# Expert dot products of the PEER layer read the token activations from PSUM copies made by the Scalar engine

A Trainium2 kernel in raw Bass, reviewed for correctness before it was run.

## The reference

~~~python
import math
import jax, jax.numpy as jnp
from jax import lax
import numpy as np
D_MODEL = 2048
BATCH = 1
SEQ = 256
DEPTH = 2
CHUNK = 64
N_A = DEPTH // 2
N_B = DEPTH - N_A
CONV_WIDTH = 31
SB_HEADS = 16
SB_HEAD_DIM = D_MODEL // SB_HEADS
Q_BLOCK = 128
PEER_HEADS = 8
N_KEYS = 128
N_EXPERTS = N_KEYS * N_KEYS
PEER_TOPK = 16
D_QUERY = 256
D_QHALF = D_QUERY // 2
TOKEN_BLOCK = 128
ALPHA = (2.0 * DEPTH) ** 0.25
DEEPNORM_BETA = (8.0 * DEPTH) ** -0.25
LN_EPS = 1e-5
kernel_name = "yoco_conformer_stickbreaking_peer"
def layer_norm(x, g, b):
    xf = x.astype(jnp.float32)
    mu = jnp.mean(xf, axis=-1, keepdims=True)
    var = jnp.mean(jnp.square(xf - mu), axis=-1, keepdims=True)
    y = (xf - mu) * lax.rsqrt(var + LN_EPS)
    return (y * g + b).astype(x.dtype)
def conformer_conv(x, w_in, b_in, w_dw, b_dw, ln_g, ln_b, w_out, b_out):
    h = x @ w_in + b_in
    a, gate = jnp.split(h, 2, axis=-1)
    h = a * jax.nn.sigmoid(gate)
    h = lax.conv_general_dilated(
        h, w_dw.astype(h.dtype), window_strides=(1,), padding=[(CONV_WIDTH - 1, 0)],
        dimension_numbers=("NWC", "WIO", "NWC"), feature_group_count=D_MODEL) + b_dw
    h = layer_norm(h, ln_g, ln_b)
    h = jax.nn.swish(h)
    return h @ w_out + b_out
def split_heads(t):
    b, s, _ = t.shape
    return t.reshape(b, s, SB_HEADS, SB_HEAD_DIM).transpose(0, 2, 1, 3)
def stick_breaking_attention(q, k, v):
    seq = q.shape[2]
    scale = SB_HEAD_DIM ** -0.5
    outs = []
    for blk in range(seq // Q_BLOCK):
        t0, t1 = blk * Q_BLOCK, (blk + 1) * Q_BLOCK
        qb = q[:, :, t0:t1]
        kb = k[:, :, :t1]
        vb = v[:, :, :t1]
        z = jnp.einsum("bhtd,bhsd->bhts", qb, kb,
                       preferred_element_type=jnp.float32) * scale
        t_idx = t0 + jnp.arange(Q_BLOCK)[:, None]
        s_idx = jnp.arange(t1)[None, :]
        mask = s_idx < t_idx
        log_one_minus = jnp.where(mask, jax.nn.log_sigmoid(-z), 0.0)
        log_rest = lax.cumsum(log_one_minus, axis=3, reverse=True) - log_one_minus
        att = jnp.where(mask, jnp.exp(jax.nn.log_sigmoid(z) + log_rest), 0.0)
        outs.append(jnp.einsum("bhts,bhsd->bhtd", att.astype(vb.dtype), vb))
    return jnp.concatenate(outs, axis=2)
def peer(x, w_q, sub_keys, u_tab, v_tab):
    b, s, d = x.shape
    n_tok = b * s
    xt = x.reshape(n_tok, d)
    q = (xt @ w_q).reshape(n_tok, PEER_HEADS, 2, D_QHALF)
    sc = jnp.einsum("thcd,hckd->thck", q, sub_keys,
                    preferred_element_type=jnp.float32)
    top_s, top_i = lax.top_k(sc, PEER_TOPK)
    cand_s = (top_s[:, :, 0, :, None] + top_s[:, :, 1, None, :]).reshape(
        n_tok, PEER_HEADS, PEER_TOPK * PEER_TOPK)
    cand_e = (top_i[:, :, 0, :, None] * N_KEYS + top_i[:, :, 1, None, :]).reshape(
        n_tok, PEER_HEADS, PEER_TOPK * PEER_TOPK)
    best_s, best_j = lax.top_k(cand_s, PEER_TOPK)
    experts = jnp.take_along_axis(cand_e, best_j, axis=-1)
    gates = jax.nn.softmax(best_s, axis=-1).astype(x.dtype)
    n_blk = n_tok // TOKEN_BLOCK
    def block_fn(args):
        xb, eb, gb = args
        u = u_tab[eb]
        h = jnp.einsum("thkd,td->thk", u, xb)
        coef = gb * jax.nn.gelu(h, approximate=False)
        return jnp.einsum("thk,thkd->td", coef, v_tab[eb])
    out = lax.map(block_fn, (xt.reshape(n_blk, TOKEN_BLOCK, d),
                             experts.reshape(n_blk, TOKEN_BLOCK, PEER_HEADS, PEER_TOPK),
                             gates.reshape(n_blk, TOKEN_BLOCK, PEER_HEADS, PEER_TOPK)))
    return out.reshape(b, s, d)
def setup_inputs(seed: int = 0) -> dict:
    key = jax.random.key(seed)
    ks = jax.random.split(key, 20)
    D = D_MODEL
    f32 = jnp.float32
    nrm = lambda k, shape, scale: jax.random.normal(k, shape, f32) * scale
    return {
        "x": jax.random.normal(ks[0], (BATCH, SEQ, D), f32),
        "conv_w_in": nrm(ks[1], (N_A, D, 2 * D), D ** -0.5),
        "conv_b_in": nrm(ks[2], (N_A, 2 * D), 0.02),
        "conv_w_dw": nrm(ks[3], (N_A, CONV_WIDTH, 1, D), CONV_WIDTH ** -0.5),
        "conv_b_dw": nrm(ks[4], (N_A, D), 0.02),
        "conv_ln_g": 1.0 + nrm(ks[5], (N_A, D), 0.02),
        "conv_ln_b": nrm(ks[6], (N_A, D), 0.02),
        "conv_w_out": nrm(ks[7], (N_A, D, D), D ** -0.5 * DEEPNORM_BETA),
        "conv_b_out": nrm(ks[8], (N_A, D), 0.02),
        "attn_w_kv": jnp.concatenate([
            nrm(ks[9], (D, D), D ** -0.5),
            nrm(ks[10], (D, D), D ** -0.5 * DEEPNORM_BETA)], axis=1),
        "attn_w_q": nrm(ks[11], (N_B, D, D), D ** -0.5),
        "attn_w_o": nrm(ks[12], (N_B, D, D), D ** -0.5 * DEEPNORM_BETA),
        "peer_w_q": nrm(ks[13], (DEPTH, D, PEER_HEADS * D_QUERY), D ** -0.5),
        "peer_sub_keys": nrm(ks[14], (DEPTH, PEER_HEADS, 2, N_KEYS, D_QHALF), D_QHALF ** -0.5),
        "peer_u": nrm(ks[15], (DEPTH, N_EXPERTS, D), D ** -0.5),
        "peer_v": nrm(ks[16], (DEPTH, N_EXPERTS, D), DEEPNORM_BETA),
        "ln_g": 1.0 + nrm(ks[17], (DEPTH, 2, D), 0.02),
        "ln_b": nrm(ks[18], (DEPTH, 2, D), 0.02),
    }
def reference(x, conv_w_in, conv_b_in, conv_w_dw, conv_b_dw, conv_ln_g, conv_ln_b,
              conv_w_out, conv_b_out, attn_w_kv, attn_w_q, attn_w_o,
              peer_w_q, peer_sub_keys, peer_u, peer_v, ln_g, ln_b):
    k_shared = None
    v_shared = None
    for i in range(DEPTH):
        if i < N_A:
            y = conformer_conv(x, conv_w_in[i], conv_b_in[i], conv_w_dw[i], conv_b_dw[i],
                               conv_ln_g[i], conv_ln_b[i], conv_w_out[i], conv_b_out[i])
        else:
            j = i - N_A
            q = split_heads(x @ attn_w_q[j])
            o = stick_breaking_attention(q, k_shared, v_shared)
            b, _, s, _ = o.shape
            y = o.transpose(0, 2, 1, 3).reshape(b, s, D_MODEL) @ attn_w_o[j]
        x = layer_norm(ALPHA * x + y, ln_g[i, 0], ln_b[i, 0])
        x = layer_norm(ALPHA * x + peer(x, peer_w_q[i], peer_sub_keys[i], peer_u[i], peer_v[i]),
                       ln_g[i, 1], ln_b[i, 1])
        if i == N_A - 1:
            kv = x @ attn_w_kv
            k_part, v_part = jnp.split(kv, 2, axis=-1)
            k_shared = split_heads(k_part)
            v_shared = split_heads(v_part)
    return x
_drawn_inputs = setup_inputs
def setup_inputs(seed=0):
    import zlib
    import numpy as np
    out = dict(_drawn_inputs(seed))
    spreads = {}
    factors = {}
    for name, (base, spread) in spreads.items():
        noise = np.random.default_rng([zlib.crc32(name.encode()), seed]).standard_normal(out[name].shape)
        drawn = base * np.exp(spread * noise) if base else spread * noise
        out[name] = __import__('jax').numpy.asarray(drawn.astype(out[name].dtype))
    for name, factor in factors.items():
        out[name] = (out[name] * factor).astype(out[name].dtype)
    return out
~~~

## The kernel before

This version passed the check below.

Parts that the change does not touch are left out, as marked.

~~~python
from contextlib import ExitStack
import concourse.bass as bass
from concourse import mybir
F32 = mybir.dt.float32
F32R = mybir.dt.float32r
U32 = mybir.dt.uint32
ALU = mybir.AluOpType
ACT = mybir.ActivationFunctionType
AX_X = mybir.AxisListType.X
P = 128
LN_EPS = 1e-5
TOPK = 16
RING = 4
U_RING = 8
G_RING = 6
D_RING = 4
BATCH = 4
FIRST_ADDS = 16
LN_STEPS = 13
LN_HEAD = 9
HEAD_STEPS = 31
PART_LOGITS = 1
PART_INDEX = 15
PART_STEPS = 18
PILOT = 4
CONV_ORDER = (0, 1, 2, 3, 4, 5, 6, 7, 9, 10, 11, 8, 13, 14, 12, 15)
CH_DIVIDED = (7, 9, 11, 13)
EARLY_HEADS = 5
def build(nc, x, conv_w_in, conv_b_in, conv_w_dw, conv_b_dw, conv_ln_g, conv_ln_b, conv_w_out, conv_b_out,
          attn_w_kv, attn_w_q, attn_w_o, peer_w_q, peer_sub_keys, peer_u, peer_v, ln_g, ln_b, out):
    _, S, D = x.shape
    KC = D // P
    TB = S // P
    W = conv_w_dw.shape[1]
    PAD = W - 1
    HEADS = D // P
    LAYERS, PH, _, NKEY, DQ = peer_sub_keys.shape
    HC = PH * 2
    NEXP = peer_u.shape[1]
    SLOTS = PH * TOPK
    GROUPS = SLOTS // U_RING
    HALF = D // 2
    TILES = TB * SLOTS
    BATCHES = P // BATCH
    ALPHA = (2.0 * LAYERS) ** 0.25
    SCALE = float(P) ** -0.5
    def head_at(h):
        return HEAD_STEPS * h + (PART_STEPS if h >= EARLY_HEADS else 0)
    def part_at(tb, half):
        n = 2 * tb + half
        return HEAD_STEPS * (PH if n else EARLY_HEADS) + PART_STEPS * n
    Q = D // 512
    PANELS = 8
    assert TB == 2 and KC == 16 and Q == 4 and NKEY == P and DQ == P and HC == KC
    P_OUT, P_WQ = 2 * PANELS, [3 * PANELS, 8 * PANELS]
    P_K, P_V, P_Q, P_O = 4 * PANELS, 5 * PANELS, 6 * PANELS, 7 * PANELS
    HALVES = 2 * PANELS
    def first_half(n):
        return 2 * (n - P_OUT)
    IN_HALVES = 2 * P_OUT
    U_OUT, U_WQ = first_half(P_OUT), [first_half(n) for n in P_WQ]
    U_K, U_V, U_Q, U_O = first_half(P_K), first_half(P_V), first_half(P_Q), first_half(P_O)
    TOKEN_MAJOR = (range(U_OUT, U_OUT + HALVES), range(U_V, U_V + HALVES), range(U_O, U_O + HALVES))
    with ExitStack() as ctx:
        def sb(name, shape, dt=F32):
            return ctx.enter_context(nc.sbuf_tensor(name, shape, dt))
        def sem(name):
            return ctx.enter_context(nc.semaphore(name))
        ps = ctx.enter_context(nc.psum_tensor("ps", [P, 8, 512], F32))
        x_tok = sb("x_tok", [P, TB, D])
        ln_rows_at = nc.sbuf_base
        ln_rows = sb("ln_rows", [P, 2, D])
# ... lines 73 to 84 left out
        NB_IN = 2 * KC
# ... lines 86 to 117 left out
        def view(at, *shape):
# ... lines 119 to 122 left out
            if len(shape) == 2:
                return v.rearrange("p (a b) -> p a b", a=shape[0])
            if len(shape) == 3:
                return v.rearrange("p (a b c) -> p a b c", a=shape[0], b=shape[1])
            return v
        conv = view(0, KC, S)
        squares = view(4096, KC, S)
# ... lines 130 to 161 left out
        AW = S + P
# ... lines 163 to 169 left out
        g_row = [sem(f"g_row{i}") for i in range(G_RING)]
        v_all = [sem(f"v_all{i}") for i in range(D_RING)]
        v_last = [sem(f"v_last{i}") for i in range(2)]
        vec_t, vec_taken = sem("vec_t"), sem("vec_taken")
        xt_ready, xt_taken = sem("xt_ready"), sem("xt_taken")
        first_sum = sem("first_sum")
        bank_sum = sem("bank_sum")
        x_split = sem("x_split")
        conv_split, o_split = sem("conv_split"), sem("o_split")
        w_rounded, w_split = sem("w_rounded"), sem("w_split")
        proj = sem("proj")
        chunk_taken = sem("chunk_taken")
        sig_ready = sem("sig_ready")
        glu_done = sem("glu_done")
        conv_steps = sem("conv_steps")
        ch_stat, ch_steps, ch_act = sem("ch_stat"), sem("ch_steps"), sem("ch_act")
        pool_free = sem("pool_free")
        pool_fed = sem("pool_fed")
        pool_steps = sem("pool_steps")
        shifted, squared = sem("shifted"), sem("squared")
        ln_steps = [sem(f"ln_steps{i}") for i in range(4)]
        ln_act = [sem(f"ln_act{i}") for i in range(4)]
        sk_ready, sk_taken = sem("sk_ready"), sem("sk_taken")
        score_ready = sem("score_ready")
        score_taken = sem("score_taken")
        route = [sem(f"route{i}") for i in range(LAYERS)]
        route_exp = sem("route_exp")
        index_copied, pool_tick = sem("index_copied"), sem("pool_tick")
        u_used = sem("u_used")
        g_used, d_used = sem("g_used"), sem("d_used")
        gelu_done, coef_done = sem("gelu_done"), sem("coef_done")
        slot_ready, slot_taken = sem("slot_ready"), sem("slot_taken")
        hot_made, hot_steps, hot_ready = sem("hot_made"), sem("hot_steps"), sem("hot_ready")
        mix_ready, mix_taken = sem("mix_ready"), sem("mix_taken")
        x_scaled, dense_sum = sem("x_scaled"), sem("dense_sum")
        act_tick = sem("act_tick")
        v_taken = sem("v_taken")
        z_ready, rest_ready, o_ready = sem("z_ready"), sem("rest_ready"), sem("o_ready")
        z_abs, z_soft, z_logit, att_masked = sem("z_abs"), sem("z_soft"), sem("z_logit"), sem("att_masked")
        z_copied, z_log, att_exp, o_copied = sem("z_copied"), sem("z_log"), sem("att_exp"), sem("o_copied")
        u_tab = peer_u.rearrange("l e d -> (l e) d")
        v_tab = peer_v.rearrange("l e (c d) -> (l e c) d", c=2)
        def panel_chan(slot):
            return ring[:, slot, :].rearrange("p (c n) -> p c n", c=KC)
        def panel_tok(slot):
            return ring[:, slot, :].rearrange("p (c n) -> p c n", c=2)
        def landed(n):
            if n < P_OUT:
                return n // RING + 1
            return P_OUT // RING + (n - P_OUT) // 2 + 1
        def raw_half(u):
            slot, m = (u // 2) % 2, u % 2
            if any(u in r for r in TOKEN_MAJOR):
                return panel_tok(slot)[:, m, :]
            return panel_chan(slot)[:, :, m * P:(m + 1) * P]
        def half_as(buf, u):
            v = buf[:, u % 2, :]
            return v if any(u in r for r in TOKEN_MAJOR) else v.rearrange("p (c n) -> p c n", c=KC)
        def buffer_free(u):
            return max(IN_HALVES, IN_HALVES + u - 1)
        def u_tile(s):
            return ring[:, s // 2, (s % 2) * D:(s % 2 + 1) * D]
        def add_tile(k):
            if k < 4:
                return work[:, 16384 + k * HALF:16384 + (k + 1) * HALF]
            return more_add[:, k - 4, :]
        def dense_bank(tb, q):
            return Q + (Q // 2) * tb + q - Q // 2
        def wait_shifted(eng, k):
            if k < KC // 2:
                eng.wait_ge(shifted, k + 1)
            elif k % 4 == 0:
                eng.wait_ge(pool_free, 1 + k // 4 + 1)
            else:
                eng.wait_ge(shifted, KC // 2 + (3 * (k // 4 - 2) + k % 4))
        block = ctx.enter_context(nc.Block())
        @block.sync
        def _(sp):
            for tb in range(TB):
                sp.dma_start(x_tok[:, tb, :], x[0, tb * P:(tb + 1) * P, :]).then_inc(x_loaded, 16)
            def by_columns(w):
                return w.rearrange("(c p) n -> p c n", p=P)
            def load_chan(w, n, col):
                sp.dma_start(panel_chan(n % RING), by_columns(w)[:, :, col:col + 256]).then_inc(panel[n % RING], 16)
            def load_rows(n):
                if n and n % 2 == 0:
                    sp.wait_ge(ln_steps[n - 1], TB * LN_STEPS)
                for i, w in enumerate((ln_g, ln_b)):
                    sp.dma_start(ln_rows[:, i, :], w[n // 2, n % 2:n % 2 + 1, :].partition_broadcast(P)) \
                      .then_inc(rows_loaded, 16)
            def load_keys(layer):
                sp.dma_start(sk_raw, peer_sub_keys[layer].rearrange("h c k d -> k (h c) d")).then_inc(sk_loaded, 16)
            sp.dma_start(vec_raw[0:NB_IN, :], conv_b_in.rearrange("l (r p) -> (l r) p", p=P)).then_inc(vec_loaded, 16)
            for i, w in enumerate((conv_b_dw, conv_ln_g, conv_ln_b)):
                at = NB_IN + i * KC
                sp.dma_start(vec_raw[at:at + KC, :], w.rearrange("l (r p) -> (l r) p", p=P)).then_inc(vec_loaded, 16)
            taps_by_row = conv_w_dw.rearrange("l w o (c p) -> (l w o c) p", p=P)
            RT = W * KC // 4
            sp.dma_start(taps_raw[0:RT, :, :], taps_by_row.rearrange("(r q) p -> q r p", q=RT)).then_inc(vec_loaded, 16)
            w_in = conv_w_in[0]
            for n in range(RING):
                load_chan(w_in, n, (n % 2) * D + (n // 2) * 256)
            load_rows(0)
# ... lines 273 to 328 left out
            for tb in range(TB):
                for half in range(2):
                    sp.wait_ge(ln_steps[3], LN_STEPS * tb + LN_HEAD + 2 * half + 2)
                    cols = slice(half * (D // 2), (half + 1) * (D // 2))
                    sp.dma_start(out[0, tb * P:(tb + 1) * P, cols], x_tok[:, tb, cols]).then_inc(stored, 16)
            sp.wait_ge(stored, 16 * TB * 2)
        @block.gpsimd
        def _(pool):
# ... lines 337 to 350 left out
            STEPS = 2 * W - 1
            pool.sem_inc(pool_free, 1)
            pool.memset(pool_pad[:, 0:PAD], 0.0).then_inc(pool_steps, STEPS)
            def product(w):
                return pool.tensor_scalar(pool_prod[:, w % 3, :], pool_pad[:, w:w + S], pool_tap[:, w:w + 1], None, ALU.mult)
            def convolve(first, last):
                with pool.Fori(first, last) as i:
# ... lines 358 to 388 left out
            for layer in range(LAYERS):
# ... lines 390 to 392 left out
                for tb in range(TB):
                    if tb == 0:
                        pool.wait_ge(w_split, U_WQ[layer] + HALVES)
                    for part in range(2):
# ... lines 397 to 400 left out
                        def gather(first, last, opening):
                            with pool.Fori(first, last) as i:
                                for half in range(2):
# ... lines 404 to 408 left out
                                    for s in range(U_RING):
# ... lines 410 to 413 left out
                                        pool.indirect_dma_start(
                                            u_tile(s), None, u_tab,
                                            bass.IndirectOffsetOnAxis(ap=index_now[:, half, s:s + 1], axis=0)).then_inc(u_row[s], 16)
                        if tb == 0 and part == 0:
# ... lines 418 to 440 left out
        def _(pe):
            pe.sem_inc(d_used, D_RING)
            def turn_x(n):
                for tb in range(TB):
                    if n == 0 and tb == 0:
                        pe.wait_ge(x_loaded, 16 * TB)
                    for j in range(KC // 4):
                        if n:
                            pe.wait_ge(ln_steps[n - 1], LN_STEPS * tb + LN_HEAD + j + 1)
                        for c in range(4):
                            mm = pe.transpose(ps[:, Q * tb + j, c * P:(c + 1) * P],
                                              x_tok[:, tb, (4 * j + c) * P:(4 * j + c + 1) * P], ident[:, :])
                        mm.then_inc(xt_ready, 1)
            def passes(k, u, hi, lo, cols, x_cols):
# ... lines 455 to 467 left out
            def split_tok(u0, hi, lo, ready, add):
                def multiply(k, tb):
                    for q in range(Q):
                        if k == KC - 1 and q:
                            mm.then_inc(bank_sum, 1)
                        for t, (w, xx) in enumerate(passes(k, u0 + k, hi, lo, None, slice(tb * P, (tb + 1) * P))):
                            mm = pe.matmul(ps[:, Q * tb + q, :], xx, w[:, q * 512:(q + 1) * 512],
                                           start=(not add and k == 0 and t == 0), stop=(k == KC - 1 and t == 2),
                                           skip_group_check=True)
                    return mm
                for k in range(KC):
                    pe.wait_ge(w_split, u0 + k + 1)
# ... lines 480 to 486 left out
            def residual(tb, q):
                return pe.matmul(ps[:, Q * tb + q, :], alpha_ident[:, :], x_tok[:, tb, q * 512:(q + 1) * 512],
                                 start=True, stop=True, skip_group_check=True)
            pe.wait_ge(consts, 9)
# ... lines 491 to 495 left out
            RT = W * KC // 4
# ... lines 497 to 538 left out
            pe.wait_ge(ch_steps, 2)
            residual_bias(1, 3)
            pe.wait_ge(ch_steps, 4)
            residual_bias(1, 2)
            split_tok(U_OUT, x_hi, conv_lo, lambda k: pe.wait_ge(conv_split, k + 1), True)
            def peer(layer):
                turn_x(1 + 2 * layer)
                pe.wait_ge(sk_loaded, 16 * (layer + 1))
                for j in range(HC // 4):
                    pe.wait_ge(x_split, 16 * layer + j + 1)
                    for c in range(4):
                        mm = pe.transpose(ps[:, j, c * P:(c + 1) * P], sk_raw[:, 4 * j + c, :], ident[:, :])
                    mm.then_inc(sk_ready, 1)
                pe.wait_ge(x_split, 16 * layer + 8)
                pe.wait_ge(sk_taken, 4 * (layer + 1))
                with pe.Fori(0, PANELS // RING) as i:
                    for s in range(RING):
                        for m in range(2):
                            j = 2 * s + m
                            pe.wait_ge(w_split, i * 8 + (U_WQ[layer] + j + 1))
                            pe.wait_ge(score_taken, i * 8 + (HC * layer + j + 1))
                            multiply_chan(U_WQ[layer] + j, j)
                        for m in range(2):
                            j = 2 * s + m
                            pe.wait_ge(chunk_taken, i * 8 + (8 + 48 * layer + j + 1))
                            for tb in range(TB):
                                mm = pe.matmul(ps[:, j, S + tb * P:S + (tb + 1) * P], q_now[:, j, tb * P:(tb + 1) * P],
                                               sk_t[:, bass.ds(i * 8 + j, 1), :].rearrange("p a b -> p (a b)"),
                                               start=True, stop=True)
                            mm.then_inc(score_ready, 1)
                pe.wait_ge(score_taken, 8 + HC * (layer + 1))
                def turn_slots(tb):
                    pe.wait_ge(route[layer], part_at(tb, 1) + PART_INDEX)
                    n = layer * TB + tb
                    if n:
                        pe.wait_ge(slot_taken, n)
                    for c in range(2):
                        pe.transpose(ps[:, 2, c * P:(c + 1) * P], row_e[:, tb, c, :], ident[:, :])
                    pe.wait_ge(coef_done, n + 1)
                    pe.transpose(ps[:, 2, 2 * P:3 * P], coef[:, tb, :], ident[:, :]).then_inc(slot_ready, 1)
                def mix_slots(tb):
                    at = (layer * TB + tb) * BATCHES
                    with pe.Fori(0, BATCHES // 2) as i:
                        for b in range(2):
                            pe.wait_ge(hot_ready, i * 2 + (at + b + 1))
                            pe.wait_ge(mix_taken, i * 2 + (at + b + 1))
                            for k in range(BATCH):
                                mm = pe.matmul(ps[:, b, k * P:(k + 1) * P], hot_2[:, b, k, :], hot_1[:, b, k, :], start=True, stop=True)
                            mm.then_inc(mix_ready, 1)
                for tb in range(TB):
                    turn_slots(tb)
                    mix_slots(tb)
                for tb in range(TB):
                    for q in range(Q // 2, Q):
                        pe.matmul(ps[:, dense_bank(tb, q), :], alpha_ident[:, :], x_tok[:, tb, q * 512:(q + 1) * 512],
                                  start=True, stop=True, skip_group_check=True)
                def weigh(row, tile):
                    for tb in range(TB):
                        for q in range(Q // 2, Q):
                            mm = pe.matmul(ps[:, dense_bank(tb, q), :], mix[tb][:, row, :], tile[:, q * 512 - HALF:(q + 1) * 512 - HALF],
                                           start=False, stop=True, skip_group_check=True)
                    return mm
                full = NKEY // D_RING - 1
                pe.wait_ge(mix_taken, 2 + BATCHES * TB * (layer + 1))
                for i in range(full):
                    for k in range(D_RING):
                        pe.wait_ge(v_all[k], (layer * full + i + 1) * 16)
                        weigh(i * D_RING + k, all_v[:, k, :]).then_inc(d_used, 1)
                for k in range(D_RING):
                    pe.wait_ge(v_last[k % 2], (2 * layer + k // 2 + 1) * 16)
                    mm = weigh(full * D_RING + k, last_v[:, k % 2, :]).then_inc(d_used, 1)
            peer(0)
            turn_x(2)
            pe.wait_ge(x_split, 16)
            split_chan(U_K, 16)
# ... lines 614 to 661 left out
        def _(act):
# ... lines 663 to 665 left out
            def take_x(n):
                for b in range(8):
# ... lines 668 to 670 left out
                    act.activation(to[:, 4 * j:4 * j + 4, tb * P:(tb + 1) * P],
                                   ps[:, b, :].rearrange("p (a b) -> p a b", a=4), ACT.Copy).then_inc(xt_taken, 1)
            def norm(n, tb):
                if tb == 0 or n % 2:
# ... lines 675 to 678 left out
            def round_half(u):
# ... lines 680 to 682 left out
                act.wait_ge(proj, buffer_free(u))
                act.activation(half_as(w_hi, u), raw_half(u), ACT.Copy).then_inc(w_rounded, 1)
            def exp_of(layer, tb, half):
                act.wait_ge(route[layer], part_at(tb, half) + PART_LOGITS)
# ... lines 687 to 689 left out
            act.wait_ge(vec_t, 1)
            act.activation(vec[:, :], ps[:, 6, 0:NB_IN + 3 * KC], ACT.Copy).then_inc(vec_taken, 1)
            act.wait_ge(vec_t, 2)
            act.activation(taps[:, :], ps[:, 7, 0:W * KC], ACT.Copy).then_inc(vec_taken, 1)
            act.wait_ge(vec_taken, 2)
            with act.Fori(0, KC // 4) as i:
# ... lines 696 to 715 left out
            def swish(k):
                act.wait_ge(ch_steps, CH_DIVIDED[k // 4])
                act.activation(conv[:, k, :], conv[:, k, :], ACT.Silu, scale=vec[:, NB_IN + KC + k:NB_IN + KC + k + 1],
                               bias=vec[:, NB_IN + 2 * KC + k:NB_IN + 2 * KC + k + 1]).then_inc(ch_act, 1)
                act.wait_ge(ch_act, 2 * k + 2)
                act.activation(x_hi[:, k, :], conv[:, k, :], ACT.Copy).then_inc(ch_act, 1)
            for k in range(4):
                swish(k)
            for u in range(2, HALVES):
                round_half(U_OUT + u)
                if u + 2 < KC:
                    swish(u + 2)
            def peer(layer):
                norm(2 * layer, 0)
                for u in range(2):
                    round_half(U_WQ[layer] + u)
                norm(2 * layer, 1)
                take_x(1 + 2 * layer)
                for j in range(4):
                    act.wait_ge(sk_ready, 4 * layer + j + 1)
                    act.activation(sk_t[:, 4 * j:4 * j + 4, :], ps[:, j, :].rearrange("p (a b) -> p a b", a=4),
                                   ACT.Copy).then_inc(sk_taken, 1)
                for c in range(0, HC, 2):
                    for m in range(c, c + 2):
                        act.wait_ge(proj, 2 * P_WQ[layer] + m + 1)
                        if m >= 8:
                            act.wait_ge(score_ready, HC * layer + m - 7)
                        act.activation(q_now[:, m % 8, :], ps[:, m % 8, 0:S], ACT.Copy).then_inc(chunk_taken, 1)
                        if m + 2 < HALVES:
                            round_half(U_WQ[layer] + m + 2)
                    for m in range(c, c + 2):
                        act.wait_ge(score_ready, HC * layer + m + 1)
                        act.activation(score[:, :, m * NKEY:(m + 1) * NKEY],
                                       ps[:, m % 8, S:2 * S].rearrange("p (t k) -> p t k", t=TB), ACT.Copy).then_inc(score_taken, 1)
                    if c == 2 * EARLY_HEADS:
                        exp_of(layer, 0, 0)
                def take_slots(tb):
                    n = layer * TB + tb
                    act.wait_ge(u_used, U_RING + (n + 1) * SLOTS)
                    act.activation(coef[:, tb, :], coef[:, tb, :], ACT.Gelu).then_inc(gelu_done, 1)
                    act.wait_ge(slot_ready, n + 1)
                    act.activation(by_slot[:, tb, :, :], ps[:, 2, 0:3 * P].rearrange("p (a b) -> p a b", a=3), ACT.Copy) \
                       .then_inc(slot_taken, 1)
                def take_mix(tb, i, b):
                    at = (layer * TB + tb) * BATCHES
                    act.wait_ge(mix_ready, i * 2 + (at + b + 1))
                    act.activation(mix[tb][:, :, bass.ds(i * (2 * BATCH) + b * BATCH, BATCH)],
                                   ps[:, b, :].rearrange("p (k a) -> p a k", k=BATCH), ACT.Copy).then_inc(mix_taken, 1)
                def weigh_hot(tb, i, b):
                    for k in range(BATCH):
                        last = act.activation(hot_1[:, b, k, :], hot_1[:, b, k, :], ACT.Copy,
                                              scale=by_slot[:, tb, 2, bass.ds(i * (2 * BATCH) + (b * BATCH + k), 1)])
                    last.then_inc(hot_ready, 1)
                exp_of(layer, 0, 1)
                for half in range(2):
                    exp_of(layer, 1, half)
                act.wait_ge(route[layer], part_at(1, 1) + PART_STEPS)
                take_slots(0)
                act.wait_ge(slot_taken, layer * TB + 1)
                at = layer * TB * BATCHES
                made = layer * BATCHES * (2 * BATCH + 2)
                with act.Fori(0, BATCHES // 2) as i:
                    for b in range(2):
                        act.wait_ge(mix_ready, i * 2 + (at + b))
                        act.sem_inc(act_tick, 1)
                        steps = 2 * BATCH + 2
                        for c, hot_c in enumerate((hot_1, hot_2)):
                            for k in range(BATCH):
                                act.activation(hot_c[:, b, k, :], iota_f[:, :], ACT.Abs, scale=-1.0,
                                               bias=by_slot[:, 0, c, bass.ds(i * (2 * BATCH) + (b * BATCH + k), 1)]).then_inc(hot_steps, 1)
                        act.wait_ge(hot_steps, i * (2 * steps) + (made + b * steps + 2 * BATCH))
                        for hot_c in (hot_1, hot_2):
                            act.activation(hot_c[:, b, :, :], hot_c[:, b, :, :], ACT.Relu, scale=-1.0, bias=1.0).then_inc(hot_steps, 1)
# ... lines 789 to 809 left out
            for u in range(U_K + 2, U_Q + 2):
                round_half(u)
                c = u - 2
                if c < U_V:
                    act.wait_ge(proj, IN_HALVES + c + 1)
                    act.activation(k_t[:, c - U_K, :], ps[:, c % 8, 0:S], ACT.Copy).then_inc(chunk_taken, 1)
                elif c == U_Q - 1:
                    act.wait_ge(first_sum, 2)
                    for b in range(8):
                        if b == Q:
                            act.wait_ge(proj, 2 * P_Q)
                        act.activation(v_tok[:, b // Q, (b % Q) * 512:(b % Q + 1) * 512], ps[:, b, :], ACT.Copy).then_inc(v_taken, 1)
            act.preload_act_table_set("natural_log_exp_and_others")
            for t in range(-1, HEADS + 3):
                if t + 3 < HEADS + 2:
                    round_half(U_Q + t + 3)
                if t + 1 < HEADS:
                    h = t + 1
                    act.wait_ge(proj, IN_HALVES + U_Q + h + 1)
                    act.activation(q_t[:, h, :], ps[:, 6 + h % 2, 0:S], ACT.Copy, scale=SCALE).then_inc(chunk_taken, 1)
                if 0 <= t - 2 < HEADS:
                    h = t - 2
                    act.wait_ge(z_logit, h + 1)
                    act.activation(att[:, h % 5, :], att[:, h % 5, :], ACT.Exp).then_inc(att_exp, 1)
                if 0 <= t - 3:
                    h = t - 3
                    act.wait_ge(o_ready, h + 1)
                    act.activation(o_hi[:, h, :], ps[:, 4 + h % 2, 0:S], ACT.Copy).then_inc(o_copied, 1)
                if 0 <= t < HEADS:
                    h = t
# ... lines 840 to 843 left out
                if t + 1 < HEADS:
                    h = t + 1
                    act.wait_ge(z_ready, h + 1)
                    if h >= 5:
                        act.wait_ge(o_ready, h - 4)
                    act.activation(att[:, h % 5, :], ps[:, h % 2, 0:AW], ACT.Copy).then_inc(z_copied, 1)
            for u in range(2, HALVES):
                round_half(U_O + u)
            peer(1)
        @block.vector
        def _(dve):
# ... lines 855 to 860 left out
            STEPS = W + 1
# ... lines 862 to 945 left out
            def norm(n, tb, wait_bank):
                mixed = n % 2 == 0
                def sums(q):
                    if mixed:
                        return ps[:, Q * tb + q, :]
                    if q < Q // 2:
                        return x_tok[:, tb, q * 512:(q + 1) * 512]
                    return ps[:, dense_bank(tb, q), :]
                at = LN_STEPS * tb
                for q in range(Q):
# ... lines 956 to 962 left out
                for c in range(2):
# ... lines 964 to 966 left out
                    elif c == 0:
                        of = x_tok[:, tb, cols]
                    else:
                        of = ps[:, dense_bank(tb, 2):dense_bank(tb, 2) + 2, :].rearrange("p a b -> p (a b)")
                    dve.scalar_tensor_tensor(out=x_tok[:, tb, cols], in0=of, scalar=mv[:, tb, 0:1], in1=ln_rows[:, 0, cols],
                                             op0=ALU.subtract, op1=ALU.mult).then_inc(ln_steps[n], 1)
                dve.wait_ge(ln_act[n], tb + 1)
                dve.reciprocal(lnv[:, tb, 2:3], lnv[:, tb, 1:2]).then_inc(ln_steps[n], 1)
                dve.wait_ge(ln_steps[n], at + LN_HEAD)
                for q in range(Q):
                    cols = slice(q * 512, (q + 1) * 512)
                    dve.scalar_tensor_tensor(out=x_tok[:, tb, cols], in0=x_tok[:, tb, cols], scalar=lnv[:, tb, 2:3],
                                             in1=ln_rows[:, 1, cols], op0=ALU.mult, op1=ALU.add).then_inc(ln_steps[n], 1)
            def top16(values, indices, table, rows, at, done):
# ... lines 981 to 1007 left out
            def route_part(layer, tb, half):
                done = route[layer]
                at = part_at(tb, half)
                HH, HS = PH // 2, SLOTS // 2
# ... lines 1012 to 1038 left out
                dve.wait_ge(done, at + 13)
                dve.tensor_scalar(index[:, tb, slots], row_f[:, 0, slots], float(layer * NEXP), None, ALU.add).then_inc(done, 1)
                dve.tensor_scalar(index_v[:, tb, slots], row_f[:, 0, slots], 2.0, float(2 * layer * NEXP), ALU.mult, ALU.add).then_inc(done, 1)
                dve.wait_ge(route_exp, 2 * TB * layer + 2 * tb + half + 1)
                dve.tensor_reduce(gsum[:, 0, heads], logits[:, heads, :], AX_X, ALU.add).then_inc(done, 1)
                dve.wait_ge(done, at + 16)
                dve.reciprocal(gsum[:, 1, heads], gsum[:, 0, heads]).then_inc(done, 1)
                dve.wait_ge(done, at + 17)
                dve.tensor_tensor(out=gate[:, tb, slots].rearrange("p (h k) -> p h k", k=TOPK), in0=logits[:, heads, :],
                                  in1=gsum[:, 1, heads].unsqueeze(2).to_broadcast([P, HH, TOPK]), op=ALU.mult).then_inc(done, 1)
                dve.wait_ge(done, at + 18)
            def x_low(n):
                for b in range(8):
                    tb, j = b // Q, b % Q
                    dve.wait_ge(xt_taken, 8 * n + b + 1)
                    part = (slice(None), slice(4 * j, 4 * j + 4), slice(tb * P, (tb + 1) * P))
                    dve.tensor_tensor(out=x_lo[part], in0=ps[:, b, :].rearrange("p (a b) -> p a b", a=4),
                                      in1=x_hi[part].bitcast(F32), op=ALU.subtract).then_inc(x_split, 1)
            def peer(layer):
                def sublayer_sum(tb, q):
                    if q < Q - 1:
                        dve.wait_ge(bank_sum, ((Q - 1) * TB) * 2 * layer + (Q - 1) * tb + q + 1)
                    elif tb == 0:
                        dve.wait_ge(first_sum, 2 * layer + 1)
                    else:
                        dve.wait_ge(proj, 2 * P_WQ[layer])
                def mixer_sum(tb, q):
                    if q == 0:
                        dve.wait_ge(g_used, G_RING + (layer + 1) * TILES - 1 + tb)
                    if q == Q // 2:
                        dve.wait_ge(d_used, D_RING + (layer + 1) * NKEY)
                for tb in range(TB):
                    norm(2 * layer, tb, lambda q: sublayer_sum(tb, q))
                x_low(1 + 2 * layer)
                def dot(tb, s, landed_at, slot):
                    dve.wait_ge(u_row[s], landed_at)
                    dve.scalar_tensor_tensor(out=u_tile(s), in0=u_tile(s), scalar=1.0, in1=x_tok[:, tb, :],
                                             op0=ALU.mult, op1=ALU.mult, accum_out=coef[:, tb, slot]).then_inc(u_used, 1)
                def dots(tb, first, last):
                    base = (layer * TB + tb) * GROUPS
                    with dve.Fori(first, last) as i:
                        for s in range(U_RING):
                            dot(tb, s, i * 16 + (base + 1) * 16, bass.ds(i * U_RING + s, 1))
                def opening_dots(first, last):
                    for s in range(first, last):
                        dot(0, s, (layer * TB * GROUPS + 1) * 16, slice(s, s + 1))
                def weights(tb):
                    dve.wait_ge(gelu_done, layer * TB + tb + 1)
                    dve.tensor_tensor(out=coef[:, tb, :], in0=coef[:, tb, :], in1=gate[:, tb, :], op=ALU.mult).then_inc(coef_done, 1)
                def add(k, tb, n, slot):
                    dve.wait_ge(g_row[k], n[0])
                    dve.wait_ge(g_used, n[1])
                    dve.scalar_tensor_tensor(out=x_tok[:, tb, 0:HALF], in0=add_tile(k), scalar=coef[:, tb, slot], in1=x_tok[:, tb, 0:HALF],
                                             op0=ALU.mult, op1=ALU.add).then_inc(g_used, 1)
                for h in range(PH):
                    if h == EARLY_HEADS:
                        route_part(layer, 0, 0)
                    if h == PH - 1:
                        opening_dots(0, RING)
                    route_head(layer, h)
                route_part(layer, 0, 1)
                opening_dots(RING, U_RING)
                dots(0, 1, GROUPS // 2)
                route_part(layer, 1, 0)
                dots(0, GROUPS // 2, GROUPS)
                route_part(layer, 1, 1)
                dots(1, 0, 1)
                weights(0)
                dots(1, 1, GROUPS)
                weights(1)
                for tb in range(TB):
                    dve.tensor_scalar(x_tok[:, tb, 0:HALF], x_tok[:, tb, 0:HALF], ALPHA, None, ALU.mult).then_inc(x_scaled, 1)
                uses = [-(-(TILES - k) // G_RING) for k in range(G_RING)]
                dve.wait_ge(slot_taken, layer * TB + 2)
                dve.wait_ge(x_scaled, (layer + 1) * TB)
                at = (layer * TB + 1) * BATCHES
                for b in range(BATCHES):
                    dve.wait_ge(mix_ready, at + b - 1)
                    for c, hot_c in enumerate((hot_1, hot_2)):
                        dve.tensor_tensor(out=hot_c[:, b % 2, :, :], in0=iota_f[:, :].unsqueeze(1).to_broadcast([P, BATCH, P]),
                                          in1=by_slot[:, 1, c, b * BATCH:(b + 1) * BATCH].unsqueeze(2).to_broadcast([P, BATCH, P]),
                                          op=ALU.is_equal).then_inc(hot_made, 1)
                    if b % 2:
                        n = b // 2
                        add(n % G_RING, n % TB, ((layer * uses[n % G_RING] + n // G_RING + 1) * 16, G_RING + layer * TILES + n - 1),
                            slice(n // TB, n // TB + 1))
                with dve.Fori(0, (TILES - FIRST_ADDS) // G_RING) as i:
                    for m in range(G_RING):
                        n = FIRST_ADDS + m
                        k = n % G_RING
                        add(k, n % TB, (i * 16 + (layer * uses[k] + n // G_RING + 1) * 16, i * G_RING + (G_RING + layer * TILES + n - 1)),
                            bass.ds(i * (G_RING // TB) + n // TB, 1))
                for tb in range(TB):
                    norm(2 * layer + 1, tb, lambda q: mixer_sum(tb, q))
            peer(0)
            dve.wait_ge(w_split, U_K)
            split_half(U_K)
            x_low(2)
            for u in range(U_K + 1, U_Q + 2):
                split_half(u)
            for t in range(-1, HEADS + 3):
                if t + 3 < HEADS + 2:
                    split_half(U_Q + t + 3)
# ... lines 1142 to 1179 left out
_INS = ["x", "conv_w_in", "conv_b_in", "conv_w_dw", "conv_b_dw", "conv_ln_g", "conv_ln_b", "conv_w_out", "conv_b_out",
        "attn_w_kv", "attn_w_q", "attn_w_o", "peer_w_q", "peer_sub_keys", "peer_u", "peer_v", "ln_g", "ln_b"]
def kernel(**inputs):
# ... lines 1183 to 1187 left out
    for name in _INS:
        a = np.ascontiguousarray(inputs[name])
        arrays[f"in_{name}"] = a
        args.append(nc.dram_tensor(f"in_{name}", a.shape, mybir.dt.from_np(a.dtype), kind="ExternalInput").ap())
    out = nc.dram_tensor("out_dram", inputs["x"].shape, F32, kind="ExternalOutput").ap()
    build(nc, *args, out)
    r = run_bass_kernel_spmd(nc, [arrays], core_ids=[0])
    return r.results[0]["out_dram"]
~~~

## The change

Each dot of a gathered expert row with its token reads two SBUF streams on the Vector engine, the row tile and `x_tok`. The change has the Scalar engine copy each token block of `x_tok` into four PSUM banks that are idle once the scores have been taken, and the dots then read that operand from PSUM. Block 0 uses banks 0-3 and block 1 uses banks 4-7, announced through the new semaphore `x_copied`. The slot transposes in bank 2 move behind `coef_done`, so that they come after the dots that still need that bank.

~~~diff
--- before.py
+++ after.py
@@ -202,8 +202,9 @@
         hot_made, hot_steps, hot_ready = sem("hot_made"), sem("hot_steps"), sem("hot_ready")
         mix_ready, mix_taken = sem("mix_ready"), sem("mix_taken")
         x_scaled, dense_sum = sem("x_scaled"), sem("dense_sum")
         act_tick = sem("act_tick")
+        x_copied = sem("x_copied")
         v_taken = sem("v_taken")
         z_ready, rest_ready, o_ready = sem("z_ready"), sem("rest_ready"), sem("o_ready")
         z_abs, z_soft, z_logit, att_masked = sem("z_abs"), sem("z_soft"), sem("z_logit"), sem("att_masked")
         z_copied, z_log, att_exp, o_copied = sem("z_copied"), sem("z_log"), sem("att_exp"), sem("o_copied")
@@ -232,8 +233,10 @@
         def add_tile(k):
             if k < 4:
                 return work[:, 16384 + k * HALF:16384 + (k + 1) * HALF]
             return more_add[:, k - 4, :]
+        def x_dots(tb):
+            return ps[:, Q * tb:Q * tb + Q, :].rearrange("p a b -> p (a b)")
         def dense_bank(tb, q):
             return Q + (Q // 2) * tb + q - Q // 2
         def wait_shifted(eng, k):
             if k < KC // 2:
@@ -571,11 +574,11 @@
                     pe.wait_ge(route[layer], part_at(tb, 1) + PART_INDEX)
                     n = layer * TB + tb
                     if n:
                         pe.wait_ge(slot_taken, n)
+                    pe.wait_ge(coef_done, n + 1)
                     for c in range(2):
                         pe.transpose(ps[:, 2, c * P:(c + 1) * P], row_e[:, tb, c, :], ident[:, :])
-                    pe.wait_ge(coef_done, n + 1)
                     pe.transpose(ps[:, 2, 2 * P:3 * P], coef[:, tb, :], ident[:, :]).then_inc(slot_ready, 1)
                 def mix_slots(tb):
                     at = (layer * TB + tb) * BATCHES
                     with pe.Fori(0, BATCHES // 2) as i:
@@ -748,8 +751,10 @@
                         act.activation(score[:, :, m * NKEY:(m + 1) * NKEY],
                                        ps[:, m % 8, S:2 * S].rearrange("p (t k) -> p t k", t=TB), ACT.Copy).then_inc(score_taken, 1)
                     if c == 2 * EARLY_HEADS:
                         exp_of(layer, 0, 0)
+                for tb in range(TB):
+                    act.activation(x_dots(tb), x_tok[:, tb, :], ACT.Copy).then_inc(x_copied, 1)
                 def take_slots(tb):
                     n = layer * TB + tb
                     act.wait_ge(u_used, U_RING + (n + 1) * SLOTS)
                     act.activation(coef[:, tb, :], coef[:, tb, :], ACT.Gelu).then_inc(gelu_done, 1)
@@ -1071,9 +1076,9 @@
                     norm(2 * layer, tb, lambda q: sublayer_sum(tb, q))
                 x_low(1 + 2 * layer)
                 def dot(tb, s, landed_at, slot):
                     dve.wait_ge(u_row[s], landed_at)
-                    dve.scalar_tensor_tensor(out=u_tile(s), in0=u_tile(s), scalar=1.0, in1=x_tok[:, tb, :],
+                    dve.scalar_tensor_tensor(out=u_tile(s), in0=u_tile(s), scalar=1.0, in1=x_dots(tb),
                                              op0=ALU.mult, op1=ALU.mult, accum_out=coef[:, tb, slot]).then_inc(u_used, 1)
                 def dots(tb, first, last):
                     base = (layer * TB + tb) * GROUPS
                     with dve.Fori(first, last) as i:
@@ -1093,16 +1098,18 @@
                 for h in range(PH):
                     if h == EARLY_HEADS:
                         route_part(layer, 0, 0)
                     if h == PH - 1:
+                        dve.wait_ge(x_copied, layer * TB + 1)
                         opening_dots(0, RING)
                     route_head(layer, h)
                 route_part(layer, 0, 1)
                 opening_dots(RING, U_RING)
                 dots(0, 1, GROUPS // 2)
                 route_part(layer, 1, 0)
                 dots(0, GROUPS // 2, GROUPS)
                 route_part(layer, 1, 1)
+                dve.wait_ge(x_copied, layer * TB + 2)
                 dots(1, 0, 1)
                 weights(0)
                 dots(1, 1, GROUPS)
                 weights(1)
~~~

## The check

The check is the build for the chip, then a run in the instruction-level simulator with its race detector on. The run must end, and the outputs must be finite and agree with the reference within bounds. The ways it can end:

A. it passes
B. a data race: two accesses to the same memory (SBUF, PSUM or DRAM) that nothing orders, a PSUM bank conflict among them
C. a semaphore race: a wait that different increments can meet, or an increment or clear that is not ordered with a wait and can change what the wait sees
D. deadlock or hang: instructions wait on each other for ever, whether the build finds the cycle, the simulator stops, or the run times out
E. NaN or inf turns up in an output or on the way
F. wrong values: finite, but they differ from the reference by more than the check allows
G. a read of memory that was never written or still holds another tile's data, or an access out of bounds
H. the build refuses the kernel: no space, an operand or instruction that the hardware rules do not allow, or a check of the builder such as low-precision accumulation
I. the chip stops the program with an error

## The review, before the run

**Banks before the copy.** `x_dots(tb)` covers banks 4·tb to 4·tb+3. The latest earlier users of banks 0-7 are the x transposes, the key transposes, the query products and the score products.
- The Scalar engine reaches the copies after `act.wait_ge(score_ready, HC * layer + m + 1)` with m = 15. All 16 score products, and every earlier PE write, are then complete.
- The Vector reads in `x_low` precede this through `x_split`, on which PE waits (`16 * layer + 8`) before the products.

Among the remaining earlier accesses are the Scalar engine's own reads of `ps[:, m % 8, S:2 * S]` for m = 8..15. Its writes follow in the same queue with no wait on `score_taken`. This is a write after a read on one strict FIFO engine, not a read after a write. It is the only pair ordered by queue position alone.

**Source of the copy.** `x_tok` is written by the Vector `norm(2 * layer, tb)`. PE's `turn_x` waits for `LN_STEPS * tb + LN_HEAD + j + 1`, whose last value is 9 + 4 = 13 steps per block. The Scalar engine then takes all eight transposed banks in `take_x`, so both blocks are final. The next writer is the `x_scaled` step on Vector, which comes after its wait for `layer * TB + 2`. Safe.

**Copy to dots.** `x_copied` rises by 2 per layer. The waits are 1 and 2 in layer 0, and 3 and 4 in layer 1. Only the Scalar engine increments it, in order. The wait for block 0 precedes `opening_dots(0, RING)`, and the wait for block 1 precedes `dots(1, 0, 1)`. While Vector reads banks 0-3, the Scalar engine may still write banks 4-7, so no bank is shared.

**Dots to the next PE writes.**
- Bank 2: `turn_slots(0)` now waits for `coef_done` n + 1 before its first transpose. That follows `weights(0)`, then `gelu_done`, then `u_used` at 8 + (n + 1)·128, so all 128 dots of block 0 have finished. In the old order, the two `row_e` transposes would have overwritten live data, so this move is needed.
- Banks 0 and 1: `mix_slots(0)` follows in PE order. Vector is then on `dots(1, 1, GROUPS)` in banks 4-7, while PE and Scalar use 0, 1 and 2. No collision.
- Banks 4-7: `dense_bank` maps to 4, 5 and 6, 7. Its first matmuls follow `turn_slots(1)`, which waits for the second `coef_done`, after every dot of block 1.

**Deadlock.** Vector now stops before head 7 until the first copy. The Scalar engine's only wait on routing before the copy is `exp_of(layer, 0, 0)` at c == 10. Vector supplies it in `route_part(layer, 0, 0)` before head 5. The scores of heads 6 and 7 need no later Vector step in the visible code. The moved PE wait closes no cycle, since `coef_done` n + 1 needs dots and Gelu, not the transposes of block n that wait for it.

**Operand rules.** The dot has one PSUM tensor input (`in1`), with the gathered row in SBUF. The Trainium skill's PSUM page allows one. Both the PSUM write and the read are fp32. The old `norm` already reads two banks as one flattened operand; four contiguous banks give 2048 elements, within the ScalarE page's PSUM limit of 4K.

**Uninitialised data, numerics.** The copies fill all 128 partitions and 2048 columns. An fp32 Copy leaves the values alone and the dot arithmetic is unchanged. Later matmuls into these banks begin with `start=True`, so accumulate bits left behind do no harm.

**Resources.** One semaphore is added to roughly a hundred. No SBUF is used.

The place that deserves the least trust is the unwaited Scalar write over banks that the same engine has just read. A detector that demanded a semaphore for same-engine write-after-read would object there, but in-order execution makes it sound.

A 0.79, B 0.11, C 0.01, D 0.03, E 0.01, F 0.01, G 0.01, H 0.02, I 0.01

Forecast: A.

## The result

The version failed with a data race.

~~~text
RaceCondition: Single-core race (core 0)
WRITE(ps) without proper synchronization with prior op READ(ps) which is Activation instruction #147, but this WRITE is only synchronized with Activation instructions through #146.
Prior Instruction I-8672 : ACT Activation wait:S[score_ready]>=15 out=[dt.float32@work_set+5888:[[20480, 128], [2048, 2], [1, 128]]] in=[dt.float32@ps_set+3328:[[4096, 128], [1, 256]], 0, 1, 0] func=ActivationFunctionType.Copy  update:S[score_taken]++1
Current Instruction I-8676 : ACT Activation out=[dt.float32@ps_set+2048:[[4096, 128], [1, 2048]]] in=[dt.float32@x_tok_set+2048:[[4096, 128], [1, 2048]], 0, 1, 0] func=ActivationFunctionType.Copy  update:S[x_copied]++1
~~~

## The repair

A later version passed the same check. Against the failing version:

~~~diff
--- before.py
+++ after.py
@@ -746,18 +746,19 @@
                         act.activation(q_now[:, m % 8, :], ps[:, m % 8, 0:S], ACT.Copy).then_inc(chunk_taken, 1)
                         if m + 2 < HALVES:
                             round_half(U_WQ[layer] + m + 2)
                     for m in range(c, c + 2):
                         act.wait_ge(score_ready, HC * layer + m + 1)
                         act.activation(score[:, :, m * NKEY:(m + 1) * NKEY],
                                        ps[:, m % 8, S:2 * S].rearrange("p (t k) -> p t k", t=TB), ACT.Copy).then_inc(score_taken, 1)
                     if c == 2 * EARLY_HEADS:
                         exp_of(layer, 0, 0)
+                act.wait_ge(score_taken, 8 + HC * (layer + 1))
                 for tb in range(TB):
                     act.activation(x_dots(tb), x_tok[:, tb, :], ACT.Copy).then_inc(x_copied, 1)
                 def take_slots(tb):
                     n = layer * TB + tb
                     act.wait_ge(u_used, U_RING + (n + 1) * SLOTS)
                     act.activation(coef[:, tb, :], coef[:, tb, :], ACT.Gelu).then_inc(gelu_done, 1)
                     act.wait_ge(slot_ready, n + 1)
                     act.activation(by_slot[:, tb, :, :], ps[:, 2, 0:3 * P].rearrange("p (a b) -> p a b", a=3), ACT.Copy) \
                        .then_inc(slot_taken, 1)
~~~

## Why

The fault is that the Scalar engine overwrites PSUM banks it has just read, with no semaphore between the last reads and the write. The failing line is `act.activation(x_dots(tb), x_tok[:, tb, :], ACT.Copy).then_inc(x_copied, 1)`. It has no wait in front of it and comes right after the loop of score reads.

**Which instructions.**
- The prior read waits on `score_ready` at 15. From `HC * layer + m + 1` with HC = 16, that is layer 0, m = 14. Its source offset 3328 is 6·512 + 256, which is bank 6 from column S on: `ps[:, m % 8, S:2 * S]`.
- The current write starts at offset 2048 in both `ps` and `x_tok`. That is tb = 1, and its 2048 columns cover banks 4 to 7. The second copy therefore overwrites bank 6.

**Why exactly this pair.**
- The copies inherit whatever the engine's earlier waits proved. The strongest is the m = 15 wait, `score_ready` at 16 in layer 0.
- PE reaches that count only after `pe.wait_ge(chunk_taken, i * 8 + (8 + 48 * layer + j + 1))`, which with i = 1 and j = 7 is 24. On the count that 8 of these predate the layer, 24 needs the m = 15 copy into `q_now`.
- In the last trip, c = 14, no `round_half` runs, since `m + 2 < HALVES` is false. The Scalar order is therefore q copy 14, q copy 15, score read 14, score read 15, copy tb = 0, copy tb = 1.
- If #146 is q copy 15, then #147 is score read 14, as the message says. The order through PE stops one instruction short.

Score reads 8 to 13 lie before q copy 15, so the same chain covers them. Banks 0 to 3 were last read at m = 8 to 11, so the first copy is not reported. Reads 14 and 15, in banks 6 and 7, are uncovered, and only the second copy touches those banks. The tool stopped at read 14.

Nothing else closes the gap. PE's own `pe.wait_ge(score_taken, 8 + HC * (layer + 1))` does wait for every score read, but nothing on the Scalar engine before the copy depends on PE passing it.

**The repair.** Its one added line is `act.wait_ge(score_taken, 8 + HC * (layer + 1))`, placed before both copies.
- Each score read increments `score_taken` once, so the threshold is 24 in layer 0 and 40 in layer 1. PE already uses the same expression for "all scores taken". The starting 8 is read off that expression; the line that sets it is left out.
- At that count, reads 14 and 15 have completed, so the wait orders the write after them. It is a real completion wait and does not merely silence the check.
- It cannot deadlock on itself, because all 16 reads stand before it on the same engine.

The diff has no other changed line. The version passes with the PSUM dots and the moved `coef_done` wait unchanged, so neither of these needed correction.

**Not settled.** The numbering of #146 is inferred from code order. Whether read 15 would have been reported next, and a wait placed only before the tb = 1 copy, were not run.

## On a chip

Harm on a chip looks unlikely, but no run shown settles it: the Trainium skill's PSUM page calls the ScalarE queue strict FIFO and reports no bank collision between two ScalarE accesses. The code also puts score read 15 and the whole 2048-column tb = 0 copy between read 14 and the write. The skill's VectorE page measures stale same-engine read-after-write without a semaphore, but gives no measurement for a write by a later instruction after a read, so only the checker is known to object.

## The review in hindsight

The review found the place and named the cause, then chose another letter. It said the Scalar engine's "writes follow in the same queue with no wait on `score_taken`", called this the place of least trust, and gave B 0.11.

The step that went wrong is "but in-order execution makes it sound". The review had just said that a detector demanding a semaphore here would object, and then let in-order execution, an argument about the chip, decide the forecast for the race detector. The kernel argues against that: it waits on its own engine's semaphores in several places, such as `act.wait_ge(ch_act, 2 * k + 2)` in `swish` and `dve.wait_ge(g_used, n[1])` in `add`. Those guard reads of fresh writes, but they show that queue position was not relied on for order at those places.

The review also treated m = 8..15 as one group. Following `score_ready` back through `chunk_taken` shows reads 8 to 13 already ordered, and only 14 and 15, in banks 6 and 7, left open. That narrows the suspicion to one write against two reads.

The other paths it closed, including bank 2, the dense banks and the deadlock check, agree with the repaired version passing.

## What to carry to other kernels

When a change gives a buffer a new writer, list its last readers on the same engine too, and find a semaphore wait that covers each of them; here the race detector did not accept queue order for a write after a read. Trace how far the existing waits reach through other engines, since a chain can cover most of a loop and stop just before its last instructions. If another engine already waits for "all taken" before reusing the buffer, the new writer probably needs the same wait.
